# Gated linear, sliding-window and memory attention with gated, normalised output projection

A Trainium2 kernel in raw Bass, and a series of changes to it. Each change is traced through the code, then its result is given.

The kernel walks 32 tiles of 128 sequence rows, and `iterations` runs the projection of tile n beside the attention of tile n-1 on all five engines. Activations and weights are split into fp16 high and low parts, the tensor engine multiplies them into PSUM, and the scalar, vector and pool engines normalise, rotate, exponentiate and gate the results. Mixed rows go to `mix_dram`, and `out_iterations` then reads them back, rescales and splits them, multiplies by the output weights, adds the residual and applies the last norm. Work is ordered by named semaphores: a producer, or the last of a run of them, raises one on completion, and consumers mostly wait for counts from `done`, whose `lag` argument expresses buffer reuse. Most same-engine dependences also go through semaphores.

## The inputs

The reference program's inputs, by name, type and shape:

~~~text
x: float32 [1, 4096, 1024]
mem: float32 [1, 256, 1024]
positions: int32 [1, 4096]
g_norm: float32 [1, 1024]
w_in: float32 [1, 1024, 3344]
w_a2: float32 [1, 16, 256]
b_a: float32 [1, 256]
g_gla: float32 [1, 128]
sinks: float32 [1, 8]
g_mem: float32 [1, 1024]
w_mem_kv: float32 [1, 1024, 512]
w_out: float32 [1, 1280, 1024]
g_final: float32 [1024]
~~~

## The kernel

This version passes the check below. Parts that the changes do not touch are left out, as marked.

~~~python
from contextlib import ExitStack
import numpy as np
import concourse.bass as bass
from concourse import mybir
F32 = mybir.dt.float32
F16 = mybir.dt.float16
I32 = mybir.dt.int32
ALU = mybir.AluOpType
ACT = mybir.ActivationFunctionType
AX = mybir.AxisListType.X
P = 128
SEQ = 4096
D = 1024
KD = D // P
MEM = 256
MB = MEM // P
CHUNK = 64
EPS = 1e-6
TILES = SEQ // P
NEG = -1e30
GLA_H, GLA_DK, GLA_DV, GLA_LR, GLA_TAU = 4, 64, 128, 16, 16.0
GLA_KW, GLA_W = GLA_H * GLA_DK, GLA_H * GLA_DV
SWA_H, SWA_KV, HD = 8, 2, 64
SWA_W, SWA_KVW = SWA_H * HD, SWA_KV * HD
XA_H = 4
XA_W = XA_H * HD
D_MIX = GLA_W + SWA_W + XA_W
KM = D_MIX // P
ROPE_HALF = HD // 8
ROPE_THETA = 500000.0
SCALE = HD ** -0.5
# ... lines 32 to 35 left out
GROUPS = (("sk", "sv", "lr"), ("sq",), ("gq", "gk"), ("xq", "xz"), ("gv",), ("gz",), ("sz",))
KVL, SQ, GQK, XQZ, GV, GZ, SZ = range(len(GROUPS))
NG = len(GROUPS)
GCOLS = [sum(_width[n] for n in g) for g in GROUPS]
GOFF = [KD * c for c in np.cumsum([0] + GCOLS[:-1]).tolist()]
W_WORDS = KD * sum(GCOLS)
X_UP = 1024.0
W_UP = 2.0 ** 14
M_UP = 2.0 ** 14
EXPONENT = 0x7F800000
def two_pi_parts(scale, bits, count):
    left, parts = 2.0 * np.pi * scale, []
    for _ in range(count):
        lsb = 2.0 ** (np.floor(np.log2(left)) - bits + 1)
        parts.append(float(np.floor(left / lsb) * lsb))
        left -= parts[-1]
    return parts
class Tile:
    def __init__(self, m, p):
        self.m, self.p = m, p
    def moved(self, k):
        n = self.p + k
        return Tile(self.m + n // 2, n % 2)
    def index(self):
        return self.m * 2 + self.p
    def done(self, per=1, lag=0):
        return self.m * (2 * per) + per * (self.p + 1 - lag)
    def done_alike(self, per=16):
        return self.m * per + per
def wait(eng, sem, value):
    if isinstance(value, int) and value <= 0:
        return
    eng.wait_ge(sem, value)
def build_kernel(nc, x, mem, pos, g_norm, w_groups, w_a2, b_a, g_gla, sinks, g_mem, w_mem, w_out, g_final, out):
    ctx = ExitStack()
    with ctx:
        def sb(name, shape, dt=F32):
            return ctx.enter_context(nc.sbuf_tensor(name, shape, dt))
        def sem(name):
            return ctx.enter_context(nc.semaphore(name))
        mix_dram = nc.dram_tensor("mix_rows", [SEQ, D_MIX], F32, kind="Internal").ap()
        W = sb("W", [P, W_WORDS])
# ... lines 78 to 110 left out
        used = [0]
        def column(n):
            used[0] += n
            assert used[0] <= 160
            return small[:, used[0] - n:used[0]]
        gn, gm, gg = column(KD), column(KD), column(1)
        minus_half = column(4)
        unscale, unscale_half = column(NG), column(NG)
        w_max, w_max1, w_all, w_pow, w_rec = column(KM), column(1), column(1), column(1), column(1)
        w_scale = column(KM)
        x_ss, x_ms, x_rs = column(1), column(1), column(1)
        s_mx, s_m, s_diff, s_sink, s_den, s_den2, s_rden = (column(SWA_H) for _ in range(7))
        c_mx, c_den, c_rden = (column(XA_H) for _ in range(3))
        g_end = column(4)
        o_ss, o_ms, o_rs, o_rc = (column(GLA_H) for _ in range(4))
        m_amax, m_pow, m_rec, m_scale, m_un = (column(1) for _ in range(5))
        w_out_un = column(1)
        sink_b = sb("sink_b", [P, SWA_H])
        def room(at, n, *shape):
            v = scratch[:, at:at + n]
            names = "abcd"[:len(shape)]
            return v.rearrange(f"p ({' '.join(names)}) -> p {' '.join(names)}", **dict(zip(names, shape)))
        probs = room(0, 1024, SWA_H, P)
        probsT = room(1024, 1024, SWA_H, P)
        xprobs = room(2048, 1024, XA_H, MEM)
# ... lines 136 to 141 left out
        def w_hi(g):
            n = KD * GCOLS[g]
            return W[:, GOFF[g]:GOFF[g] + n // 2].bitcast(F16).rearrange("p (k c) -> p k c", k=KD)
        def w_lo(g):
            n = KD * GCOLS[g]
            return W[:, GOFF[g] + n // 2:GOFF[g] + n].bitcast(F16).rearrange("p (k c) -> p k c", k=KD)
# ... lines 148 to 160 left out
        g_fin = scratch[:, 7424:8448]
        def bank(name):
            return ctx.enter_context(nc.psum_tensor(name, [P, 512], F32))
        proj = [bank("proj0"), bank("proj1")]
        turn = [bank("turn0"), bank("turn1")]
        score = [bank("score0"), bank("score1")]
        decay_ps = bank("decay_ps")
        kv_ps = bank("kv_ps")
        sem_names = """ mem_in_s memw_in wout_in gfin_in small_in
            set_up_steps b_chain id_zero id_set  later_one later_cut misc_set pads_set pads2_set     ang_done
            ang_abs sin_done cos_done
            mem_sq mem_ms mem_rs mem_scaled mem_T mem_T_out memk_ps memk_out memv_ps memv_out
              wmax1 wall_s     wscale2_s   w_hi_s w_lo_s
            x_ss_s x_ms_s x_rs_s x_hi_s x_lo_s xT_hi_ps xT_lo_ps hT_hi_s hT_lo_s
            kvl_out sq_out gqk_out tanh_s xz_out xq_out gv_out gz_out sz_out
            cs_s rope_t_s rope_s q_pad_s k_win_s v_win_s
            kT_ps qTa_ps qTb_ps gqT_ps kT_s lrT_s qTa_s qTb_s gqT_s xqT_s
            lr_ps la_abs la_exp la_ln la_s decay_cum decay_s g_end_s k_dec_s
            s_ps s_mx_s s_m_s s_d_s s_diff_s s_exp_s s_sink_s s_den_s s_den2_s s_rden_s s_rdc_s s_gate_s
# ... lines 180 to 190 left out
        proj_ps = [sem(f"proj_ps{g}") for g in range(NG)]
        def split_through(eng, g):
            eng.wait_ge(s["w_hi_s"], KD * (g + 1))
            eng.wait_ge(s["w_lo_s"], KD * (g + 1))
        block = ctx.enter_context(nc.Block())
        def iterations(eng, body):
            body(Tile(0, 0), project=True, attend=False)
            body(Tile(0, 1), project=True, attend=True, first=True)
            with eng.Fori(1, TILES // 2 - 1) as m:
                body(Tile(m, 0), project=True, attend=True)
                body(Tile(m, 1), project=True, attend=True)
            body(Tile(TILES // 2 - 1, 0), project=True, attend=True)
            body(Tile(TILES // 2 - 1, 1), project=True, attend=True, last=True)
            body(Tile(TILES // 2, 0), project=False, attend=True, last=True)
        def out_iterations(eng, body):
            body(Tile(0, 0), True)
            body(Tile(0, 1), True)
            with eng.Fori(1, TILES // 2 - 1) as m:
                body(Tile(m, 0), True)
                body(Tile(m, 1), True)
            body(Tile(TILES // 2 - 1, 0), True)
            body(Tile(TILES // 2 - 1, 1), False)
        last_reader = {KVL: "kvl_out", SQ: "sq_out", GQK: "gqk_out", XQZ: "xq_out", GV: "gv_out", GZ: "gz_out",
                       SZ: "sz_out"}
        proj_bank = lambda t, g: proj[(t.p + g) % 2]
        @block.sync
        def _(sp):
            sp.dma_start(mem_in, mem.rearrange("(b p) d -> p b d", p=P)).then_inc(s["mem_in_s"], 16)
            sp.dma_start(mem_w, w_mem).then_inc(s["memw_in"], 16)
            sp.dma_start(x_in[:, 0, :], x[0:P, :]).then_inc(x_in_s[0], 16)
            for g in range(NG):
# ... lines 222 to 224 left out
                if g == 0:
                    sp.dma_start(x_in[:, 1, :], x[P:2 * P, :]).then_inc(x_in_s[1], 16)
            def body(n, project, attend, first=False, last=False):
                if project and not last:
                    nxt = n.moved(2)
                    row = sp.snap(nxt.index() * P) if not isinstance(n.m, int) else nxt.index() * P
                    if not (isinstance(n.m, int) and nxt.index() >= TILES):
                        wait(sp, s["x_hi_s"], n.done())
                        sp.wait_ge(s["x_lo_s"], n.done())
                        sp.dma_start(x_in[:, n.p, :], x[bass.ds(row, P), :]).then_inc(x_in_s[n.p], 16)
                if last and project:
                    for g in (SQ, GQK, XQZ):
                        sp.wait_ge(proj_ps[g], TILES)
                    sp.dma_start(wo_raw, w_out).then_inc(s["wout_in"], 16)
                if attend:
                    t = n.moved(-1)
                    row = sp.snap(t.index() * P) if not isinstance(n.m, int) else t.index() * P
                    sp.wait_ge(s["mix_s"], t.done(6))
                    sp.dma_start(mix_dram[bass.ds(row, P), :], mix).then_inc(s["mix_out"], 16)
            iterations(sp, body)
            sp.wait_ge(s["mix_out"], 16 * TILES)
            sp.dma_start(m_in[0], mix_dram[0:P, :]).then_inc(m_in_s[0], 16)
            sp.dma_start(x_in[:, 0, :], x[0:P, :]).then_inc(xr_in_s[0], 16)
            sp.dma_start(m_in[1], mix_dram[P:2 * P, :]).then_inc(m_in_s[1], 16)
            sp.dma_start(x_in[:, 1, :], x[P:2 * P, :]).then_inc(xr_in_s[1], 16)
            sp.dma_start(g_fin, g_final.partition_broadcast(P)).then_inc(s["gfin_in"], 16)
            def out_body(b, more):
                fixed = isinstance(b.m, int)
                nxt = b.moved(2)
                row = b.index() * P if fixed else sp.snap(b.index() * P)
                row2 = nxt.index() * P if fixed else sp.snap(nxt.index() * P)
                if not (fixed and nxt.index() >= TILES):
                    sp.wait_ge(s["b_hi"], b.done())
                    sp.wait_ge(s["b_lo"], b.done())
                    sp.dma_start(m_in[b.p], mix_dram[bass.ds(row2, P), :]).then_inc(m_in_s[b.p], 16)
                    sp.wait_ge(s["y_res0"], b.done())
                    sp.wait_ge(s["y_res1"], b.done())
                    sp.dma_start(x_in[:, b.p, :], x[bass.ds(row2, P), :]).then_inc(xr_in_s[b.p], 16)
                sp.wait_ge(s["y_fin"], b.done())
                sp.dma_start(out[bass.ds(row, P), :], y).then_inc(s["y_out"], 16)
            out_iterations(sp, out_body)
            sp.wait_ge(s["y_out"], 16 * TILES)
        @block.gpsimd
        def _(pool):
            g = nc.gpsimd
            g.memset(ident[:], 0.0).then_inc(s["id_zero"], 1)
            g.memset(later[:], 1.0 / GLA_TAU).then_inc(s["later_one"], 1)
            g.memset(minus_half, -0.5).then_inc(s["misc_set"], 1)
            g.memset(lrT[:], 1.0).then_inc(s["misc_set"], 1)
            g.memset(halves[:], 0.0).then_inc(s["misc_set"], 1)
            g.memset(q_pad[:], 0.0).then_inc(s["misc_set"], 1)
            g.memset(k_win[:], 0.0).then_inc(s["misc_set"], 1)
            g.memset(v_win[:], 0.0).then_inc(s["misc_set"], 1)
            g.memset(state[:], 0.0).then_inc(s["misc_set"], 1)
            g.memset(memT_k[:], 0.0).then_inc(s["misc_set"], 1)
            pool.wait_ge(s["misc_set"], 8)
            g.memset(halves[0:CHUNK, 0:1], 1.0 / GLA_TAU).then_inc(s["pads_set"], 1)
            g.memset(halves[CHUNK:P, 1:2], 1.0 / GLA_TAU).then_inc(s["pads_set"], 1)
            pool.wait_ge(s["pads_set"], 2)
            pool.wait_ge(s["id_zero"], 1)
            g.affine_select(out=ident[:], in_=ident[:], compare_op=ALU.not_equal, fill=1.0, base=0,
                            pattern=[[-1, P]], channel_multiplier=1).then_inc(s["id_set"], 1)
            pool.wait_ge(s["later_one"], 1)
            g.affine_select(out=later[:], in_=later[:], compare_op=ALU.is_gt, fill=0.0, base=0,
                            pattern=[[-1, P]], channel_multiplier=1).then_inc(s["later_cut"], 1)
            pool.wait_ge(s["later_cut"], 1)
            g.memset(later[CHUNK:P, 0:CHUNK], 0.0).then_inc(s["pads_set"], 1)
            pool.wait_ge(s["pads_set"], 3)
            pool.wait_ge(s["id_set"], 1)
            g.tensor_copy(ident16[:], ident[:]).then_inc(s["id_set"], 1)
            for b in range(MB):
                pool.wait_ge(s["mem_ms"], b + 1)
                g.tensor_tensor(m_rec[:, :] if b else m_pow[:, :], m_scale[:, :] if b else m_amax[:, :],
                                minus_half[:, 0:1], ALU.pow).then_inc(s["mem_rs"], 1)
            def row_pow(t):
                pool.wait_ge(s["x_ms_s"], t.done())
                wait(pool, s["x_hi_s"], t.done(lag=1))
                wait(pool, s["x_lo_s"], t.done(lag=1))
                g.tensor_tensor(x_rs, x_ms, minus_half[:, 0:1], ALU.pow).then_inc(s["x_rs_s"], 1)
            def all_max(k):
                pool.wait_ge(s["wmax1"], k + 1)
                g.partition_all_reduce(w_all, w_max1, P, bass.bass_isa.ReduceOp.max).then_inc(s["wall_s"], 1)
            row_pow(Tile(0, 0))
            def body(n, project, attend, first=False, last=False):
                t = n.moved(-1)
                tp = t.p
                if not attend:
                    for k in range(GQK + 3):
                        all_max(k)
                if project:
                    heads = qkv[:, n.p, 0:SWA_W + SWA_KVW].rearrange("p (h d) -> p h d", d=HD)
                    x1, x2 = heads[:, :, 0:ROPE_HALF], heads[:, :, ROPE_HALF:2 * ROPE_HALF]
                    shape = [P, SWA_H + SWA_KV, ROPE_HALF]
                    c = cs[:, 0:1, :].to_broadcast(shape)
                    sn = cs[:, 1:2, :].to_broadcast(shape)
                    pool.wait_ge(s["cs_s"], n.done())
                    pool.wait_ge(s["kvl_out"], n.done())
                    pool.wait_ge(s["sq_out"], n.done())
                    for i, (a, b) in enumerate(((x1, c), (x2, sn), (x2, c), (x1, sn))):
                        g.tensor_tensor(rope_t[:, i], a, b, ALU.mult).then_inc(s["rope_t_s"], 1)
                    pool.wait_ge(s["rope_t_s"], n.done(4))
                    g.tensor_tensor(x1, rope_t[:, 0], rope_t[:, 1], ALU.subtract).then_inc(s["rope_s"], 1)
                    g.tensor_tensor(x2, rope_t[:, 2], rope_t[:, 3], ALU.add).then_inc(s["rope_s"], 1)
                    if not (last and project):
                        row_pow(n.moved(1))
                if not attend:
                    for k in range(GQK + 3, NG):
                        all_max(k)
                    split_through(pool, NG - 1)
                    g.memset(k_dec, 0.0).then_inc(s["pads2_set"], 1)
                    g.memset(gqT, 0.0).then_inc(s["pads2_set"], 1)
                if attend:
                    pool.wait_ge(s["s_rden_s"], t.done())
                    g.tensor_tensor(s_den, s_rden, unscale_half[:, SZ:SZ + 1].to_broadcast([P, SWA_H]), ALU.mult)\
                        .then_inc(s["s_rdc_s"], 1)
                    sg = gates[:, tp, GLA_W:GLA_W + SWA_W].rearrange("p (h d) -> p h d", d=HD)
                    pool.wait_ge(s["s_rdc_s"], t.done())
                    g.tensor_tensor(sg, sg, s_den.unsqueeze(2).to_broadcast([P, SWA_H, HD]), ALU.mult)\
                        .then_inc(s["s_gate_s"], 1)
                    pool.wait_ge(s["x_rden_s"], t.done())
                    g.tensor_tensor(c_den, c_rden, unscale_half[:, XQZ:XQZ + 1].to_broadcast([P, XA_H]), ALU.mult)\
                        .then_inc(s["x_rdc_s"], 1)
                    xg = gates[:, tp, GLA_W + SWA_W:D_MIX].rearrange("p (h d) -> p h d", d=HD)
                    pool.wait_ge(s["x_rdc_s"], t.done())
                    g.tensor_tensor(xg, xg, c_den.unsqueeze(2).to_broadcast([P, XA_H, HD]), ALU.mult)\
                        .then_inc(s["x_gate_s"], 1)
                    pool.wait_ge(s["o_ms_s"], t.done())
                    g.tensor_tensor(o_rs, o_ms, minus_half, ALU.pow).then_inc(s["o_rs_s"], 1)
                    pool.wait_ge(s["o_rs_s"], t.done())
                    g.tensor_tensor(o_rc, o_rs, unscale_half[:, GZ:GZ + 1].to_broadcast([P, GLA_H]), ALU.mult)\
                        .then_inc(s["o_rc_s"], 1)
            iterations(pool, body)
            all_max(NG)
            def out_body(b, more):
                pool.wait_ge(s["y_ms"], b.done())
                g.tensor_tensor(x_rs, x_ms, minus_half[:, 0:1], ALU.pow).then_inc(s["y_rs"], 1)
            out_iterations(pool, out_body)
        @block.scalar
        def _(act):
            a = nc.scalar
            for dst, src in ((gn, g_norm), (gm, g_mem), (gg, g_gla)):
                act.dma_start(dst, src).then_inc(s["small_in"], 16)
            act.dma_start(la_e[:, 0:TILES].bitcast(I32), pos).then_inc(s["small_in"], 16)
            act.dma_start(wa2[0:GLA_LR, :], w_a2).then_inc(s["small_in"], 16)
            act.dma_start(wa2[GLA_LR:GLA_LR + 1, :], b_a).then_inc(s["small_in"], 16)
            act.dma_start(sink_b[:], sinks.partition_broadcast(P)).then_inc(s["small_in"], 16)
            act.wait_ge(s["mem_in_s"], 16)
            for b in range(MB):
                a.activation((x_hi, x_lo)[b][:], mem_in[:, b, :], ACT.Square,
                             accum_out=(s_mx if b == 0 else s_m)[:, 0:1]).then_inc(s["mem_sq"], 1)
            for b in range(MB):
                act.wait_ge(s["mem_rs"], b + 1)
                a.activation(mem_in[:, b, :], mem_in[:, b, :], ACT.Copy, scale=(m_rec if b else m_pow))\
                    .then_inc(s["mem_scaled"], 1)
            def x_square(t):
                act.wait_ge(x_in_s[t.p], t.done_alike())
                wait(act, s["x_ms_s"], t.done(lag=1))
                wait(act, s["xT_hi_ps"], t.done(lag=1))
                a.activation(x_hi[:], x_in[:, t.p, :], ACT.Square, accum_out=x_ss).then_inc(s["x_ss_s"], 1)
            def x_high(t):
                act.wait_ge(s["x_rs_s"], t.done())
                act.wait_ge(s["x_ss_s"], t.done())
                a.activation(x_hi[:], x_in[:, t.p, :], ACT.Copy, scale=x_rs).then_inc(s["x_hi_s"], 1)
            def hT_high(t):
                act.wait_ge(s["xT_hi_ps"], t.done())
                wait(act, proj_ps[SZ], t.done(lag=2))
                a.activation(hT_hi[:, t.p, :], turn[0][:].bitcast(F16), ACT.Copy).then_inc(s["hT_hi_s"], 1)
            act.wait_ge(s["mem_scaled"], 2)
            x_square(Tile(0, 0))
            act.wait_ge(s["ang_done"], 1)
            a.activation(cos_sin[:, :, 1, :], cos_sin[:, :, 1, :], ACT.Sin).then_inc(s["sin_done"], 1)
            act.wait_ge(s["ang_abs"], 2)
# ... lines 397 to 399 left out
            for j in range(2):
                act.wait_ge(s["memk_ps"], j + 1)
                for b in range(2):
                    rows = slice(b * HD, (b + 1) * HD)
                    act.wait_ge(s["misc_set"], 8)
                    a.activation(memT_k[rows, 2 * j + b, :], score[j][rows, 0:MEM], ACT.Copy)\
                        .then_inc(s["memk_out"], 1)
            for b in range(MB):
                act.wait_ge(s["memv_ps"], b + 1)
                a.activation(mem_v[:, b, :], score[b][:, 256:256 + XA_W], ACT.Copy).then_inc(s["memv_out"], 1)
            def split_high(g):
                act.wait_ge(s["wscale2_s"], g + 1)
                if g == GZ:
                    act.wait_ge(s["memk_ps"], 2)
                    act.wait_ge(s["memv_ps"], 2)
                r = raw[g % 2][:, 0:KD * GCOLS[g]].rearrange("p (k c) -> p k c", k=KD)
                for k in range(KD):
                    a.activation(w_hi(g)[:, k, :], r[:, k, :], ACT.Copy, scale=w_scale[:, k:k + 1])\
                        .then_inc(s["w_hi_s"], 1)
            def project_out(g, n):
                if g in (SQ,):
                    return
                act.wait_ge(proj_ps[g], n.done())
                ps = proj_bank(n, g)
                if g == KVL:
                    a.activation(qkv[:, n.p, SWA_W:], ps[:, 0:GCOLS[g]], ACT.Copy, scale=unscale[:, g:g + 1])\
                        .then_inc(s["kvl_out"], 1)
                elif g == GQK:
                    a.activation(gqk[:, n.p, :], ps[:], ACT.Copy, scale=unscale[:, g:g + 1])\
                        .then_inc(s["gqk_out"], 1)
                elif g == GV:
                    a.activation(gv[:], ps[:], ACT.Copy, scale=unscale[:, g:g + 1]).then_inc(s["gv_out"], 1)
                else:
                    cols = slice(XA_W, 2 * XA_W) if g == XQZ else slice(0, 512)
                    width = cols.stop - cols.start
                    before = {XQZ: ("sz_out", 1), GZ: ("xz_out", 0), SZ: ("gz_out", 0)}[g]
                    wait(act, s[before[0]], n.done(lag=before[1]))
                    if g == XQZ:
                        wait(act, s["o_ss_s"], n.done(4, lag=2))
                    a.activation(tanh_z[:, 0:width], ps[:, cols], ACT.Tanh, scale=unscale_half[:, g:g + 1])\
                        .then_inc(s["tanh_s"], 1)
            def pad_queries(n):
                act.wait_ge(s["rope_s"], n.done(2))
                act.wait_ge(s["misc_set"], 8)
                wait(act, s["qTa_ps"], n.done(lag=1))
                wait(act, s["qTb_ps"], n.done(lag=1))
                q = qkv[:, n.p, 0:SWA_W].rearrange("p (h d) -> p h d", d=HD)
                for c in range(2):
                    rows = slice(c * CHUNK, (c + 1) * CHUNK)
                    a.activation(q_pad[rows, :, c, :], q[rows], ACT.Copy).then_inc(s["q_pad_s"], 1)
            def body(n, project, attend, first=False, last=False):
# ... lines 451 to 478 left out
                wait(act, s["la_s"], t.done(lag=1))
                a.activation(la_e[:], decay_ps[:, 0:GLA_KW], ACT.Abs).then_inc(s["la_abs"], 1)
                act.wait_ge(s["la_abs"], t.done())
                a.activation(la_e[:], la_e[:], ACT.Exp, scale=-1.0).then_inc(s["la_exp"], 1)
                act.wait_ge(s["la_exp"], t.done())
                a.activation(la_e[:], la_e[:], ACT.Ln, bias=1.0).then_inc(s["la_ln"], 1)
                if project:
                    project_out(GQK, n)
# ... lines 487 to 510 left out
                if project:
                    project_out(GZ, n)
                act.wait_ge(s["xTb_ps"], t.done())
                wait(act, s["ox_ps"], t.done(lag=1))
                a.activation(xprobsT[:, 4:8, :], turn[1][:], ACT.Copy).then_inc(s["xTb_s"], 1)
                if project:
                    project_out(SZ, n)
                act.wait_ge(s["og_ps"], t.done())
                wait(act, s["o_ms_s"], t.done(lag=1))
                act.wait_ge(s["sz_out"], n.done() if project else TILES)
                for h in range(GLA_H):
                    a.activation(tanh_z[:, h * GLA_DV:(h + 1) * GLA_DV], score[0][:, h * GLA_DV:(h + 1) * GLA_DV], ACT.Square,
                                 accum_out=o_ss[:, h:h + 1]).then_inc(s["o_ss_s"], 1)
            iterations(act, body)
            act.wait_ge(s["wo_cols"], 2)
            for g in (GV, GZ, SZ):
                act.wait_ge(proj_ps[g], TILES)
            for k in range(KM):
                a.activation(wo_hi[:, k, :], wo_raw[:, k, :], ACT.Copy, scale=w_scale[:, k:k + 1])\
                    .then_inc(s["w_hi_s"], 1)
            def mix_high(b):
                act.wait_ge(s["b_scale"], b.done())
                act.wait_ge(m_in_s[b.p], b.done_alike())
                wait(act, s["bT_hi"], b.done(lag=1))
                a.activation(m_hi, m_in[b.p], ACT.Copy, scale=m_scale).then_inc(s["b_hi"], 1)
            def mixT_high(b):
                act.wait_ge(s["bT_hi"], b.done())
                wait(act, s["y_ps1"], b.done(lag=2))
                a.activation(mT_hi[b.p][:, 0:D], turn[0][:].bitcast(F16), ACT.Copy).then_inc(s["bT_hi_s"], 1)
                a.activation(mT_hi[b.p][:, D:D_MIX], turn[1][:].bitcast(F16)[:, 0:D_MIX - D], ACT.Copy)\
                    .then_inc(s["bT_hi_s"], 1)
            mix_high(Tile(0, 0))
            mixT_high(Tile(0, 0))
            def out_body(b, more):
                if more:
                    mix_high(b.moved(1))
                    mixT_high(b.moved(1))
                act.wait_ge(s["y_res0"], b.done())
                act.wait_ge(s["y_res1"], b.done())
                a.activation(gates[:, 0, 0:D], y, ACT.Square, accum_out=x_ss).then_inc(s["y_ss"], 1)
            out_iterations(act, out_body)
        @block.vector
        def _(dve):
            v = nc.vector
            dve.wait_ge(s["small_in"], 16 * 7)
            steps = [0]
            def step(ins):
                steps[0] += 1
                ins.then_inc(s["set_up_steps"], 1)
                dve.wait_ge(s["set_up_steps"], steps[0])
            posf = la[:, 0:TILES]
            ang = cos_sin[:, :, 1, :]
# ... lines 563 to 582 left out
            dve.wait_ge(s["ang_abs"], 2)
            v.tensor_copy(turns_f, ang).then_inc(s["ang_done"], 1)
            for b in range(MB):
                dve.wait_ge(s["mem_sq"], b + 1)
                v.tensor_scalar(m_scale if b else m_amax, (s_mx if b == 0 else s_m)[:, 0:1], 1.0 / D, EPS,
                                ALU.mult, ALU.add).then_inc(s["mem_ms"], 1)
            def x_mean(t):
                dve.wait_ge(s["x_ss_s"], t.done())
                wait(dve, s["x_rs_s"], t.done(lag=1))
                v.tensor_scalar(x_ms, x_ss, 1.0 / D / X_UP ** 2, EPS / X_UP ** 2, ALU.mult, ALU.add)\
                    .then_inc(s["x_ms_s"], 1)
            def x_low(t):
                dve.wait_ge(s["x_rs_s"], t.done())
                dve.wait_ge(s["x_hi_s"], t.done())
                wait(dve, s["xT_lo_ps"], t.done(lag=1))
                v.scalar_tensor_tensor(out=x_lo[:], in0=x_in[:, t.p, :], scalar=x_rs, in1=x_hi[:], op0=ALU.mult,
                                       op1=ALU.subtract).then_inc(s["x_lo_s"], 1)
            def hT_low(t):
                dve.wait_ge(s["xT_lo_ps"], t.done())
                wait(dve, proj_ps[SZ], t.done(lag=2))
                v.tensor_copy(hT_lo[:, t.p, :], turn[1][:].bitcast(F16)).then_inc(s["hT_lo_s"], 1)
            x_mean(Tile(0, 0))
            x_low(Tile(0, 0))
            for k in range(KD):
                for b in range(MB):
# ... lines 608 to 610 left out
                    v.tensor_scalar(memT[:, k, b * P:(b + 1) * P], bk[:, (i % 4) * P:(i % 4 + 1) * P],
                                    gm[:, k:k + 1], None, ALU.mult).then_inc(s["mem_T_out"], 1)
            hT_low(Tile(0, 0))
            def power_scale(k):
                dve.wait_ge(s["wall_s"], k + 1)
                step(v.tensor_scalar(w_all, w_all, 1e-20, None, ALU.max))
                step(v.tensor_scalar(w_pow.bitcast(I32), w_all.bitcast(I32), EXPONENT, None, ALU.bitwise_and))
                step(v.reciprocal(w_rec, w_pow))
# ... lines 619 to 637 left out
            def project_out(g, n):
                ps = proj_bank(n, g)
                if g == SQ:
                    dve.wait_ge(proj_ps[g], n.done())
                    v.tensor_scalar(qkv[:, n.p, 0:SWA_W], ps[:], unscale[:, g:g + 1], None, ALU.mult)\
                        .then_inc(s["sq_out"], 1)
                elif g in (XQZ, GZ, SZ):
                    dve.wait_ge(s["tanh_s"], n.done(3) - {XQZ: 2, GZ: 1, SZ: 0}[g])
                    cols, at, name = {XQZ: (slice(XA_W, 2 * XA_W), GLA_W + SWA_W, "xz_out"),
                                      GZ: (slice(0, 512), 0, "gz_out"), SZ: (slice(0, 512), GLA_W, "sz_out")}[g]
                    width = cols.stop - cols.start
                    v.scalar_tensor_tensor(out=gates[:, n.p, at:at + width], in0=tanh_z[:, 0:width], scalar=1.0,
                                           in1=ps[:, cols], op0=ALU.add, op1=ALU.mult).then_inc(s[name], 1)
                    if g == XQZ:
                        wait(dve, s["gqT_ps"], n.done(lag=1))
                        v.tensor_scalar(xq[:], ps[:, 0:XA_W], unscale[:, g:g + 1], None, ALU.mult)\
                            .then_inc(s["xq_out"], 1)
            def tile_cos_sin(n):
                wait(dve, s["rope_t_s"], n.done(4, lag=1))
                v.tensor_scalar(cs[:], cos_sin[:, bass.ds(n.index(), 1)], 1.0, None, ALU.mult)\
                    .then_inc(s["cs_s"], 1)
            def pad_keys(n):
                dve.wait_ge(s["rope_s"], n.done(2))
                dve.wait_ge(s["misc_set"], 8)
                wait(dve, s["kT_ps"], n.done(lag=1))
                k = qkv[:, n.p, SWA_W:SWA_W + SWA_KVW].rearrange("p (h d) -> p h d", d=HD)
                v.tensor_copy(k_win[:, n.p, :, 1, :], k).then_inc(s["k_win_s"], 1)
                v.tensor_copy(k_win[0:CHUNK, n.p, :, 0, :], k[0:CHUNK]).then_inc(s["k_win_s"], 1)
                v.tensor_copy(k_win[CHUNK:P, 1 - n.p, :, 0, :], k[CHUNK:P]).then_inc(s["k_win_s"], 1)
            def pad_values(n):
                wait(dve, s["os_ps"], n.done(lag=1))
                dve.wait_ge(s["kvl_out"], n.done())
                dve.wait_ge(s["misc_set"], 8)
                val = qkv[:, n.p, SWA_W + SWA_KVW:SWA_W + 2 * SWA_KVW]
                v.tensor_copy(v_win[0:CHUNK, n.p, :], val[0:CHUNK]).then_inc(s["v_win_s"], 1)
                v.tensor_copy(v_win[CHUNK:P, 1 - n.p, :], val[CHUNK:P]).then_inc(s["v_win_s"], 1)
            def body(n, project, attend, first=False, last=False):
# ... lines 675 to 785 left out
                for c in range(2):
                    for j in range(2):
                        if c or not first:
                            dve.wait_ge(s["state_s"], (t.done(4) - 2) if c else t.done(4, lag=1))
                        v.scalar_tensor_tensor(out=state[:, c, j, :], in0=state[:, 1 - c, j, :],
                                               scalar=g_end[:, 2 * j + c:2 * j + c + 1],
# ... lines 792 to 808 left out
                v.tensor_tensor(mix[:, GLA_W:GLA_W + SWA_W], score[1][:], gates[:, tp, GLA_W:GLA_W + SWA_W],
                                ALU.mult).then_inc(s["mix_s"], 1)
                dve.wait_ge(s["o_ss_s"], t.done(4))
                wait(dve, s["o_rs_s"], t.done(lag=1))
                v.tensor_scalar(o_ms, o_ss, 1.0 / GLA_DV, EPS, ALU.mult, ALU.add).then_inc(s["o_ms_s"], 1)
                dve.wait_ge(s["ox_ps"], t.done())
                dve.wait_ge(s["x_gate_s"], t.done())
# ... lines 816 to 828 left out
            step(v.tensor_scalar(w_max[:, 0:GLA_H], w_max[:, 0:GLA_H], gg, None, ALU.mult))
            v.tensor_reduce(w_max1, w_max, AX, ALU.max, apply_absolute_value=True).then_inc(s["wmax1"], 1)
            power_scale(NG)
            v.tensor_scalar(w_scale[:, 0:KM], minus_half[:, 0:1].to_broadcast([P, KM]), w_rec, -2.0 * W_UP,
                            ALU.mult, ALU.mult).then_inc(s["wo_cols"], 1)
            dve.wait_ge(s["wo_cols"], 1)
            v.tensor_scalar(w_scale[:, 0:GLA_H], w_scale[:, 0:GLA_H], gg, None, ALU.mult).then_inc(s["wo_cols"], 1)
            step(v.tensor_scalar(w_out_un, w_pow, 1.0 / W_UP / M_UP, None, ALU.mult))
            dve.wait_ge(s["wo_cols"], 2)
            def mix_low(b):
                dve.wait_ge(m_in_s[b.p], b.done_alike())
                wait(dve, s["b_hi"], b.done(lag=1))
                wait(dve, s["b_lo"], b.done(lag=1))
                v.tensor_reduce(m_amax, m_in[b.p], AX, ALU.max, apply_absolute_value=True).then_inc(s["b_chain"], 1)
                dve.wait_ge(s["b_chain"], b.done(4) - 3)
                v.tensor_scalar(m_amax, m_amax, 1e-20, None, ALU.max).then_inc(s["b_chain"], 1)
                dve.wait_ge(s["b_chain"], b.done(4) - 2)
                v.tensor_scalar(m_pow.bitcast(I32), m_amax.bitcast(I32), EXPONENT, None, ALU.bitwise_and)\
                    .then_inc(s["b_chain"], 1)
                dve.wait_ge(s["b_chain"], b.done(4) - 1)
                v.reciprocal(m_rec, m_pow).then_inc(s["b_chain"], 1)
                dve.wait_ge(s["b_chain"], b.done(4))
                v.tensor_scalar(m_scale, m_rec, M_UP, None, ALU.mult).then_inc(s["b_scale"], 1)
                un = (m_un, o_ms[:, 0:1])[b.p]
                wait(dve, s["y_res1"], b.done(lag=2))
                v.tensor_scalar(un, m_pow, w_out_un, None, ALU.mult).then_inc(s["b_un"], 1)
                dve.wait_ge(s["b_hi"], b.done())
                wait(dve, s["bT_lo"], b.done(lag=1))
                v.scalar_tensor_tensor(out=m_lo, in0=m_in[b.p], scalar=m_scale, in1=m_hi, op0=ALU.mult,
                                       op1=ALU.subtract).then_inc(s["b_lo"], 1)
            def mixT_low(b):
                dve.wait_ge(s["bT_lo"], b.done())
                wait(dve, s["y_ps1"], b.done(lag=2))
                v.tensor_copy(mT_lo[b.p][:, 0:D], score[0][:].bitcast(F16)).then_inc(s["bT_lo_s"], 1)
                v.tensor_copy(mT_lo[b.p][:, D:D_MIX], score[1][:].bitcast(F16)[:, 0:D_MIX - D])\
                    .then_inc(s["bT_lo_s"], 1)
            for k in range(KM):
                dve.wait_ge(s["w_hi_s"], KD * NG + k + 1)
                v.scalar_tensor_tensor(out=wo_lo[:, k, :], in0=wo_raw[:, k, :], scalar=w_scale[:, k:k + 1],
                                       in1=wo_hi[:, k, :], op0=ALU.mult, op1=ALU.subtract).then_inc(s["w_lo_s"], 1)
            mix_low(Tile(0, 0))
            mixT_low(Tile(0, 0))
            def out_body(b, more):
                if more:
                    mix_low(b.moved(1))
                un = (m_un, o_ms[:, 0:1])[b.p]
                dve.wait_ge(s["b_un"], b.done())
                dve.wait_ge(xr_in_s[b.p], b.done_alike())
                wait(dve, s["y_out"], b.done(16, lag=1))
                for h in range(2):
                    dve.wait_ge(s[f"y_ps{h}"], b.done())
                    ps = (proj if h == 0 else (decay_ps, kv_ps))[b.p]
                    cols = slice(h * 512, (h + 1) * 512)
                    v.scalar_tensor_tensor(out=y[:, cols], in0=ps[:], scalar=un, in1=x_in[:, b.p, cols],
                                           op0=ALU.mult, op1=ALU.add).then_inc(s[f"y_res{h}"], 1)
                    if more and h == 0:
                        mixT_low(b.moved(1))
                dve.wait_ge(s["y_ss"], b.done())
                v.tensor_scalar(x_ms, x_ss, 1.0 / D, EPS, ALU.mult, ALU.add).then_inc(s["y_ms"], 1)
                dve.wait_ge(s["y_rs"], b.done())
                if not isinstance(b.m, int) or b.index() < 2:
                    dve.wait_ge(s["gfin_in"], 16)
                v.scalar_tensor_tensor(out=y, in0=y, scalar=x_rs, in1=g_fin, op0=ALU.mult, op1=ALU.mult)\
                    .then_inc(s["y_fin"], 1)
            out_iterations(dve, out_body)
        @block.tensor
        def _(pe):
            t_ = nc.tensor
            def mm(o, l, r, first, last):
                return t_.matmul(o, lhsT=l, rhs=r, start=first, stop=last)
            def x_turn(t):
                for half, bk, ready, done in ((x_hi, turn[0], "x_hi_s", "xT_hi_ps"), (x_lo, turn[1], "x_lo_s", "xT_lo_ps")):
                    pe.wait_ge(s[ready], t.done())
                    for k in range(KD):
                        i = t_.transpose(bk[:].bitcast(F16)[:, k * P:(k + 1) * P], half[:, k * P:(k + 1) * P], ident16[:])
                    i.then_inc(s[done], 1)
            def project(g, n):
# ... lines 906 to 908 left out
                two_back = (g - 2) % NG
                wait(pe, s[last_reader[two_back]], n.done(lag=1 if g < 2 else 0))
                for k in range(KD):
                    hi = hT_hi[:, n.p, k * P:(k + 1) * P]
# ... lines 913 to 916 left out
                i.then_inc(proj_ps[g], 1)
            pe.wait_ge(s["id_set"], 2)
            pe.wait_ge(s["mem_scaled"], 2)
            for k in range(KD):
# ... lines 921 to 934 left out
            for b in range(MB):
# ... lines 936 to 938 left out
                ins.then_inc(s["memv_ps"], 1)
            def body(n, project_, attend, first=False, last=False):
                t = n.moved(-1)
                tp = t.p
# ... lines 943 to 1069 left out
            def mix_turn(b):
                for half, banks, ready, done, free in ((m_hi, turn, "b_hi", "bT_hi", "bT_hi_s"),
                                                       (m_lo, score, "b_lo", "bT_lo", "bT_lo_s")):
                    pe.wait_ge(s[ready], b.done())
                    wait(pe, s[free], b.done(2, lag=1))
                    for k in range(KM):
                        i = t_.transpose(banks[k // 8][:].bitcast(F16)[:, (k % 8) * P:(k % 8 + 1) * P],
                                         half[:, k * P:(k + 1) * P], ident16[:])
                    i.then_inc(s[done], 1)
# ... lines 1079 to 1082 left out
            def out_body(b, more):
                pe.wait_ge(s["bT_hi_s"], b.done(2))
                pe.wait_ge(s["bT_lo_s"], b.done(2))
                for h in range(2):
                    ps = (proj if h == 0 else (decay_ps, kv_ps))[b.p]
                    wait(pe, s[f"y_res{h}"], b.done(lag=2))
                    cols = slice(h * 512, (h + 1) * 512)
                    for k in range(KM):
                        hi = mT_hi[b.p][:, k * P:(k + 1) * P]
                        lo = mT_lo[b.p][:, k * P:(k + 1) * P]
                        mm(ps[:], hi, wo_hi[:, k, cols], k == 0, False)
                        mm(ps[:], hi, wo_lo[:, k, cols], False, False)
                        i = mm(ps[:], lo, wo_hi[:, k, cols], False, k == KM - 1)
                    i.then_inc(s[f"y_ps{h}"], 1)
                    if h == 0 and more:
                        mix_turn(b.moved(1))
            out_iterations(pe, out_body)
_OUT = (1, SEQ, D)
def kernel(**inputs):
# ... lines 1102 to 1126 left out
    args = {n: nc.dram_tensor(n, a.shape, _mybir.dt.from_np(a.dtype), kind="ExternalInput").ap()
            for n, a in arrays.items()}
    out = nc.dram_tensor("out", (SEQ, D), F32, kind="ExternalOutput").ap()
# ... lines 1130 to 1135 left out
~~~

## The check

Each version is built for the chip and then run in the instruction-level simulator with its race detector on. The run must end, and the outputs must be finite and agree with the reference within bounds. A version can fail by a data race (a PSUM bank conflict among them), a semaphore race, a deadlock, NaN or inf, wrong values, a read of memory that it has not written, or a refusal by the build. The simulator fills memory that was never written with NaN and refuses most reads of bytes that still belong to an earlier tile.

## Change 1, to the kernel above

This one passes the check and is taken as given; a later change starts from it.

~~~diff
--- before.py
+++ after.py
@@ -203,13 +203,13 @@
             body(Tile(TILES // 2 - 1, 1), project=True, attend=True, last=True)
             body(Tile(TILES // 2, 0), project=False, attend=True, last=True)
         def out_iterations(eng, body):
-            body(Tile(0, 0), True)
-            body(Tile(0, 1), True)
+            body(Tile(0, 0), 2)
+            body(Tile(0, 1), 2)
             with eng.Fori(1, TILES // 2 - 1) as m:
-                body(Tile(m, 0), True)
-                body(Tile(m, 1), True)
-            body(Tile(TILES // 2 - 1, 0), True)
-            body(Tile(TILES // 2 - 1, 1), False)
+                body(Tile(m, 0), 2)
+                body(Tile(m, 1), 2)
+            body(Tile(TILES // 2 - 1, 0), 1)
+            body(Tile(TILES // 2 - 1, 1), 0)
         last_reader = {KVL: "kvl_out", SQ: "sq_out", GQK: "gqk_out", XQZ: "xq_out", GV: "gv_out", GZ: "gz_out",
                        SZ: "sz_out"}
         proj_bank = lambda t, g: proj[(t.p + g) % 2]
~~~

## Change 2, to the kernel above

This one passes the check and is taken as given; a later change starts from it.

~~~diff
--- before.py
+++ after.py
@@ -434,8 +434,6 @@
                     width = cols.stop - cols.start
                     before = {XQZ: ("sz_out", 1), GZ: ("xz_out", 0), SZ: ("gz_out", 0)}[g]
                     wait(act, s[before[0]], n.done(lag=before[1]))
-                    if g == XQZ:
-                        wait(act, s["o_ss_s"], n.done(4, lag=2))
                     a.activation(tanh_z[:, 0:width], ps[:, cols], ACT.Tanh, scale=unscale_half[:, g:g + 1])\
                         .then_inc(s["tanh_s"], 1)
             def pad_queries(n):
~~~

## Change 3, on top of change 1

~~~diff
--- before.py
+++ after.py
@@ -123,7 +123,8 @@
         c_mx, c_den, c_rden = (column(XA_H) for _ in range(3))
         g_end = column(4)
         o_ss, o_ms, o_rs, o_rc = (column(GLA_H) for _ in range(4))
-        m_amax, m_pow, m_rec, m_scale, m_un = (column(1) for _ in range(5))
+        m_amax, m_pow, m_rec, m_scale = (column(1) for _ in range(4))
+        m_un, m_un_now = column(2), column(2)
         w_out_un = column(1)
         sink_b = sb("sink_b", [P, SWA_H])
         def room(at, n, *shape):
@@ -167,7 +168,7 @@
         decay_ps = bank("decay_ps")
         kv_ps = bank("kv_ps")
         sem_names = """ mem_in_s memw_in wout_in gfin_in small_in
-            set_up_steps b_chain id_zero id_set  later_one later_cut misc_set pads_set pads2_set     ang_done
+            set_up_steps b_chain b_un_now id_zero id_set  later_one later_cut misc_set pads_set pads2_set     ang_done
             ang_abs sin_done cos_done
             mem_sq mem_ms mem_rs mem_scaled mem_T mem_T_out memk_ps memk_out memv_ps memv_out
               wmax1 wall_s     wscale2_s   w_hi_s w_lo_s
@@ -541,10 +542,12 @@
                     .then_inc(s["bT_hi_s"], 1)
             mix_high(Tile(0, 0))
             mixT_high(Tile(0, 0))
+            mix_high(Tile(0, 1))
             def out_body(b, more):
                 if more:
-                    mix_high(b.moved(1))
                     mixT_high(b.moved(1))
+                if more == 2:
+                    mix_high(b.moved(2))
                 act.wait_ge(s["y_res0"], b.done())
                 act.wait_ge(s["y_res1"], b.done())
                 a.activation(gates[:, 0, 0:D], y, ACT.Square, accum_out=x_ss).then_inc(s["y_ss"], 1)
@@ -849,9 +852,8 @@
                 v.reciprocal(m_rec, m_pow).then_inc(s["b_chain"], 1)
                 dve.wait_ge(s["b_chain"], b.done(4))
                 v.tensor_scalar(m_scale, m_rec, M_UP, None, ALU.mult).then_inc(s["b_scale"], 1)
-                un = (m_un, o_ms[:, 0:1])[b.p]
-                wait(dve, s["y_res1"], b.done(lag=2))
-                v.tensor_scalar(un, m_pow, w_out_un, None, ALU.mult).then_inc(s["b_un"], 1)
+                wait(dve, s["b_un_now"], b.done(lag=2))
+                v.tensor_scalar(m_un[:, b.p:b.p + 1], m_pow, w_out_un, None, ALU.mult).then_inc(s["b_un"], 1)
                 dve.wait_ge(s["b_hi"], b.done())
                 wait(dve, s["bT_lo"], b.done(lag=1))
                 v.scalar_tensor_tensor(out=m_lo, in0=m_in[b.p], scalar=m_scale, in1=m_hi, op0=ALU.mult,
@@ -868,11 +870,12 @@
                                        in1=wo_hi[:, k, :], op0=ALU.mult, op1=ALU.subtract).then_inc(s["w_lo_s"], 1)
             mix_low(Tile(0, 0))
             mixT_low(Tile(0, 0))
+            mix_low(Tile(0, 1))
             def out_body(b, more):
-                if more:
-                    mix_low(b.moved(1))
-                un = (m_un, o_ms[:, 0:1])[b.p]
+                un = m_un_now[:, b.p:b.p + 1]
                 dve.wait_ge(s["b_un"], b.done())
+                v.tensor_copy(un, m_un[:, b.p:b.p + 1]).then_inc(s["b_un_now"], 1)
+                dve.wait_ge(s["b_un_now"], b.done())
                 dve.wait_ge(xr_in_s[b.p], b.done_alike())
                 wait(dve, s["y_out"], b.done(16, lag=1))
                 for h in range(2):
@@ -883,6 +886,8 @@
                                            op0=ALU.mult, op1=ALU.add).then_inc(s[f"y_res{h}"], 1)
                     if more and h == 0:
                         mixT_low(b.moved(1))
+                    if more == 2 and h == 0:
+                        mix_low(b.moved(2))
                 dve.wait_ge(s["y_ss"], b.done())
                 v.tensor_scalar(x_ms, x_ss, 1.0 / D, EPS, ALU.mult, ALU.add).then_inc(s["y_ms"], 1)
                 dve.wait_ge(s["y_rs"], b.done())
~~~

The output phase runs `mix_high` and `mix_low` two tiles ahead, and each tile's `m_un` column is copied to `m_un_now` before use. Two things are to be checked: whether the waits of `mix_high`, `mix_low`, `mix_turn` and the `m_in` loads form no cycle in the new order, and whether each `m_un_now` column is overwritten only after the `y_res1` step two tiles earlier has read it.

For tile b the vector engine runs `mix_low(b.moved(2))` between its two `y_res` steps. It needs `m_in` of b+2, which the sync engine loads before its own `y_res1` wait on b. It raises `b_scale` before waiting for `b_hi` of b+2, and the scalar engine's `mix_high(b.moved(2))` precedes its `y_res0` wait. Both need `mix_turn` of b+1, which follows the h = 0 matmuls of b and uses `b_hi` and `b_lo` made during b-1 or the prologue. The `y_ps1` wait in `mixT_high` and `mixT_low` is for b-1. No edge leads back, and two prologue calls plus tiles 0 to 29 give 32 calls.

The copy into `m_un_now` at tile b reuses the column of b-2. In that tile's `out_body` the vector engine waited for `y_ss`, raised by a Square that itself waited for `y_res0` and `y_res1`; both readers are done. `mix_low` of b+2 waits for `b_un_now` at b+1, so `m_un` is copied before it is rewritten. `column` reaches 159 of 160.

Verdict: it passes the check.

Result: the version passed the check.

## Change 4, to the kernel above

~~~diff
--- before.py
+++ after.py
@@ -517,9 +517,8 @@
                     project_out(SZ, n)
                 act.wait_ge(s["og_ps"], t.done())
                 wait(act, s["o_ms_s"], t.done(lag=1))
-                act.wait_ge(s["sz_out"], n.done() if project else TILES)
                 for h in range(GLA_H):
-                    a.activation(tanh_z[:, h * GLA_DV:(h + 1) * GLA_DV], score[0][:, h * GLA_DV:(h + 1) * GLA_DV], ACT.Square,
+                    a.activation(la_e[:, 0:GLA_DV], score[0][:, h * GLA_DV:(h + 1) * GLA_DV], ACT.Square,
                                  accum_out=o_ss[:, h:h + 1]).then_inc(s["o_ss_s"], 1)
             iterations(act, body)
             act.wait_ge(s["wo_cols"], 2)
~~~

The four Squares that accumulate `o_ss` now write their elementwise result to `la_e[:, 0:GLA_DV]` instead of slices of `tanh_z`, and the `sz_out` wait before them goes. Two things are to be checked: whether the vector engine's read of `la_e` for the same tile is finished before the first Square, and whether the Squares and the next tile's Abs, all writing `la_e`, are ordered.

Abs, Exp and Ln fill `la_e`, each held behind the one before by `la_abs` and `la_exp`, and `wait(act, s["la_s"], t.done(lag=1))` holds the next tile's Abs behind the vector engine's read. The line of that read is not printed. Whatever orders it concerns the read and the first Square, and cannot order one Square against another. The removed `sz_out` wait stood before writes to `tanh_z`, which the Squares no longer make.

`for h in range(GLA_H):` issues four Squares, and `la_e[:, 0:GLA_DV]` is columns 0 to 127 for every h. The `tanh_z` slices were four disjoint blocks of 128 columns. The waits on `og_ps` and `o_ms_s` stand before the loop, and inside it there is none; `o_ss_s` is raised but not awaited. Square h = 1 therefore rewrites all 128 columns with nothing showing that h = 0 has finished.

This write-after-write race comes in the first attending `body`, before the next tile's Abs. The sums go to four different `o_ss` columns and the squares are a by-product, so between the Squares only the detector's rule is broken.

Verdict: it fails with a data race.

Result: the version failed with a data race.

~~~text
RaceCondition: Single-core race (core 0)
WRITE(la_e) without proper synchronization with prior op WRITE(la_e) which is Activation instruction #113, but this WRITE is only synchronized with Activation instructions through #110.
Prior Instruction I-705 : ACT Activation wait:S[og_ps]>=1 out=[dt.float32@la_e_set:[[256, 128], [1, 128]], dt.float32@small_set+134:[[160, 128], [1, 1]]] in=[dt.float32@score0_set:[[512, 128], [1, 128]], 0, 1, 0] func=ActivationFunctionType.Square  update:S[o_ss_s]++1
Current Instruction I-706 : ACT Activation out=[dt.float32@la_e_set:[[256, 128], [1, 128]], dt.float32@small_set+135:[[160, 128], [1, 1]]] in=[dt.float32@score0_set+128:[[512, 128], [1, 128]], 0, 1, 0] func=ActivationFunctionType.Square  update:S[o_ss_s]++1
~~~

## Change 5, on top of change 2

~~~diff
--- before.py
+++ after.py
@@ -305,12 +305,15 @@
                 pool.wait_ge(s["wmax1"], k + 1)
                 g.partition_all_reduce(w_all, w_max1, P, bass.bass_isa.ReduceOp.max).then_inc(s["wall_s"], 1)
             row_pow(Tile(0, 0))
+            for k in range(NG):
+                all_max(k)
+            split_through(pool, NG - 1)
+            g.memset(k_dec, 0.0).then_inc(s["pads2_set"], 1)
+            g.memset(gqT, 0.0).then_inc(s["pads2_set"], 1)
+            pool.wait_ge(s["misc_set"], 8)
             def body(n, project, attend, first=False, last=False):
                 t = n.moved(-1)
                 tp = t.p
-                if not attend:
-                    for k in range(GQK + 3):
-                        all_max(k)
                 if project:
                     heads = qkv[:, n.p, 0:SWA_W + SWA_KVW].rearrange("p (h d) -> p h d", d=HD)
                     x1, x2 = heads[:, :, 0:ROPE_HALF], heads[:, :, ROPE_HALF:2 * ROPE_HALF]
@@ -327,12 +330,6 @@
                     g.tensor_tensor(x2, rope_t[:, 2], rope_t[:, 3], ALU.add).then_inc(s["rope_s"], 1)
                     if not (last and project):
                         row_pow(n.moved(1))
-                if not attend:
-                    for k in range(GQK + 3, NG):
-                        all_max(k)
-                    split_through(pool, NG - 1)
-                    g.memset(k_dec, 0.0).then_inc(s["pads2_set"], 1)
-                    g.memset(gqT, 0.0).then_inc(s["pads2_set"], 1)
                 if attend:
                     pool.wait_ge(s["s_rden_s"], t.done())
                     g.tensor_tensor(s_den, s_rden, unscale_half[:, SZ:SZ + 1].to_broadcast([P, SWA_H]), ALU.mult)\
@@ -370,7 +367,7 @@
             act.dma_start(sink_b[:], sinks.partition_broadcast(P)).then_inc(s["small_in"], 16)
             act.wait_ge(s["mem_in_s"], 16)
             for b in range(MB):
-                a.activation((x_hi, x_lo)[b][:], mem_in[:, b, :], ACT.Square,
+                a.activation(x_hi[:, 0:D], mem_in[:, b, :], ACT.Square,
                              accum_out=(s_mx if b == 0 else s_m)[:, 0:1]).then_inc(s["mem_sq"], 1)
             for b in range(MB):
                 act.wait_ge(s["mem_rs"], b + 1)
@@ -515,9 +512,8 @@
                     project_out(SZ, n)
                 act.wait_ge(s["og_ps"], t.done())
                 wait(act, s["o_ms_s"], t.done(lag=1))
-                act.wait_ge(s["sz_out"], n.done() if project else TILES)
                 for h in range(GLA_H):
-                    a.activation(tanh_z[:, h * GLA_DV:(h + 1) * GLA_DV], score[0][:, h * GLA_DV:(h + 1) * GLA_DV], ACT.Square,
+                    a.activation(la_e[:, 0:GLA_DV], score[0][:, h * GLA_DV:(h + 1) * GLA_DV], ACT.Square,
                                  accum_out=o_ss[:, h:h + 1]).then_inc(s["o_ss_s"], 1)
             iterations(act, body)
             act.wait_ge(s["wo_cols"], 2)
~~~

The pool engine's `all_max` calls, `split_through` and two memsets move ahead of `body`, and the `mem_in` and `o_ss` Squares write to `x_hi` and `la_e`. Two things are to be checked: whether every `wmax1`, `w_hi_s` and `w_lo_s` increment awaited there comes without a signal from the pool's `body`, and whether `la_e` has been read before the Squares overwrite it.

`all_max(k)` for k = 0 to 6 waits for `wmax1` at k + 1 and answers with `wall_s`, for which `power_scale(k)` waits. `split_through(pool, NG - 1)` needs 8 * 7 = 56 on `w_hi_s` and on `w_lo_s`. These waits sit on the pool's queue and order nothing among the scalar engine's Squares.

The four `o_ss` Squares all write `la_e[:, 0:GLA_DV]`, with no wait inside `for h in range(GLA_H):`. Even with the vector engine's read finished, the second is unordered against the first. That is a fault, but it lies at the end of the scalar engine's first attending `body`.

The scalar engine meets another one earlier. After its seven small DMAs and `act.wait_ge(s["mem_in_s"], 16)`, both passes of the `MB` loop write `x_hi[:, 0:D]`, and no wait for `mem_sq` stands between them. The second pass overwrites 1,024 columns whose first writer is not known to have completed, a write-after-write race on `x_hi`. Only the sums in `s_mx` and `s_m` are wanted, so here the detector's rule is broken without harm to a chip's numbers.

Verdict: it fails with a data race.

Result: the version failed with a data race.

~~~text
RaceCondition: Single-core race (core 0)
WRITE(x_hi) without proper synchronization with prior op WRITE(x_hi) which is Activation instruction #8, but this WRITE is only synchronized with Activation instructions through #0.
Prior Instruction I-524 : ACT Activation wait:S[mem_in_s]>=16 out=[dt.float16@x_hi_set:[[1024, 128], [1, 1024]], dt.float32@small_set+62:[[160, 128], [1, 1]]] in=[dt.float32@W_set+18560:[[26752, 128], [1, 1024]], 0, 1, 0] func=ActivationFunctionType.Square  update:S[mem_sq]++1
Current Instruction I-525 : ACT Activation out=[dt.float16@x_hi_set:[[1024, 128], [1, 1024]], dt.float32@small_set+70:[[160, 128], [1, 1]]] in=[dt.float32@W_set+19584:[[26752, 128], [1, 1024]], 0, 1, 0] func=ActivationFunctionType.Square  update:S[mem_sq]++1
~~~
